# A change to a kernel

A Trainium2 kernel in raw Bass. Each change is traced through the code before it is run; then its result is given, and at the end why.

## The inputs

From the reference program:

~~~python
D_MODEL = 1024
BATCH = 1
SEQ = 512
DEPTH = 2
N_A = DEPTH // 2
N_B = DEPTH - N_A
HG_DK = 128
HG_HEADS = D_MODEL // HG_DK
HG_DV = D_MODEL // HG_HEADS
HG_WIDTH = HG_HEADS * HG_DK
HG_VWIDTH = HG_HEADS * HG_DV
HG_CHUNK = 64
ATT_HD = 64
ATT_QH = D_MODEL // ATT_HD
ATT_KVH = 4
ATT_G = ATT_QH // ATT_KVH
WINDOW = 128
FFN_HIDDEN = -(-8 * D_MODEL // (3 * 256)) * 256
PLE_DIM = 256
DEEPNORM_ALPHA = (2.0 * DEPTH) ** 0.25
DEEPNORM_BETA = (8.0 * DEPTH) ** -0.25
LN_EPS = 1e-5
RMS_EPS = 1e-6
kernel_name = 'yoco_hgrn2_swa_sink_alibi_deepnorm'
_drawn_inputs = setup_inputs
def setup_inputs(seed: int = 0) -> dict:
    key = jax.random.key(seed)
    ks = jax.random.split(key, 24)
    D = D_MODEL
    nrm = lambda k, shape, scale: jax.random.normal(k, shape, jnp.float32) * scale
    kvd = ATT_KVH * ATT_HD
    qd = ATT_QH * ATT_HD
    return {
        'x': nrm(ks[0], (BATCH, SEQ, D), 1.0),
        'p': nrm(ks[1], (DEPTH, BATCH, SEQ, PLE_DIM), 1.0),
        'a_w_in': jnp.concatenate([
            nrm(ks[2], (N_A, D, 2 * HG_WIDTH), D ** -0.5),
            nrm(ks[3], (N_A, D, HG_VWIDTH), D ** -0.5 * DEEPNORM_BETA),
            nrm(ks[4], (N_A, D, HG_VWIDTH), D ** -0.5)], axis=-1),
        'a_lower_bound': nrm(ks[5], (N_A + 1, HG_WIDTH), 0.5),
        'a_norm_gain': 1.0 + nrm(ks[6], (N_A, HG_DV), 0.05),
        'a_w_out': nrm(ks[7], (N_A, HG_VWIDTH, D), HG_VWIDTH ** -0.5 * DEEPNORM_BETA),
        'kv_w': jnp.concatenate([
            nrm(ks[8], (D, kvd), D ** -0.5),
            nrm(ks[9], (D, kvd), D ** -0.5 * DEEPNORM_BETA)], axis=-1),
        'kv_b': nrm(ks[10], (2 * kvd,), 0.02),
        'b_w_q': nrm(ks[11], (N_B, D, qd), D ** -0.5),
        'b_b_q': nrm(ks[12], (N_B, qd), 0.02),
        'b_sinks': nrm(ks[13], (N_B, ATT_QH), 1.0),
        'b_w_out': nrm(ks[14], (N_B, qd, D), qd ** -0.5 * DEEPNORM_BETA),
        'b_b_out': nrm(ks[15], (N_B, D), 0.02),
        'ffn_w_gate_up': nrm(ks[16], (DEPTH, D, 2 * FFN_HIDDEN), D ** -0.5),
        'ffn_w_down': nrm(ks[17], (DEPTH, FFN_HIDDEN, D), FFN_HIDDEN ** -0.5 * DEEPNORM_BETA),
        'ple_w_up': nrm(ks[18], (DEPTH, PLE_DIM, D), PLE_DIM ** -0.5 * DEEPNORM_BETA),
        'ple_w_gate': nrm(ks[19], (DEPTH, D, D), D ** -0.5),
        'ple_b_gate': nrm(ks[20], (DEPTH, D), 0.02),
        'ln_gain': 1.0 + nrm(ks[21], (DEPTH, 3, D), 0.05),
        'ln_bias': nrm(ks[22], (DEPTH, 3, D), 0.02),
    }
def setup_inputs(seed=0):
    import zlib
    import numpy as np
    out = dict(_drawn_inputs(seed))
    spreads = {}
    factors = {'a_lower_bound': 4.652,
     'a_norm_gain': 5.055,
     'kv_b': 8.0,
     'b_b_q': 64.0,
     'b_sinks': 7.24,
     'b_b_out': 4.05,
     'ple_b_gate': 27.74}
    for name, (base, spread) in spreads.items():
        noise = np.random.default_rng([zlib.crc32(name.encode()), seed]).standard_normal(out[name].shape)
        drawn = base * np.exp(spread * noise) if base else spread * noise
        out[name] = __import__('jax').numpy.asarray(drawn.astype(out[name].dtype))
    for name, factor in factors.items():
        out[name] = (out[name] * factor).astype(out[name].dtype)
    return out
~~~

## The kernel

This version passes the check below. Parts that the changes do not touch are left out, as marked.

~~~python
from contextlib import ExitStack
import concourse.bass as bass
from concourse import mybir
F32 = mybir.dt.float32
F32R = mybir.dt.float32r
BF16 = mybir.dt.bfloat16
U16 = mybir.dt.uint16
ALU = mybir.AluOpType
ACT = mybir.ActivationFunctionType
AX_X = mybir.AxisListType.X
P = 128
def yoco_trunk(nc, x_in, p_in, a_w_in, a_lb, a_gain, a_w_out, kv_w, kv_b, w_q, b_q, sinks, w_o, b_o,
               w_gu, w_dn, w_up, w_gate, b_gate, ln_g, ln_b, out):
    S, D = x_in.shape[1:]
    NT = D // P
    TT = S // P
    HEADS = NT
    KVD = kv_w.shape[1] // 2
    KVH, HD = 4, 64
# ... lines 20 to 28 left out
    LEVELS = P.bit_length() - 1
    FT = F // P
    PARTS = [8, 8, FT - 16]
# ... lines 32 to 37 left out
    R_HG = 0
    R_WO = R_HG + HEADS
    at = R_WO + NT // 4
# ... lines 41 to 56 left out
    M_HG, M_GU, M_AT = 0, [[8, 16, 24], [38, 46, 54]], 30
    with ExitStack() as ctx:
# ... lines 59 to 66 left out
        mid_hi = sb("mid_hi", [P, NT, S], F32R)
        mid_lo = sb("mid_lo", [P, NT, S], F32R)
# ... lines 69 to 77 left out
        vec = sb("vec", [P, 160])
        lbs = sb("lbs", [P, 3, HEADS])
# ... lines 80 to 87 left out
        q_t, f_t, k_raw, k_dec, q_dec, g_t = (carve(S) for _ in range(6))
# ... lines 89 to 93 left out
        tot = [f_t] + [carve(S >> l) for l in range(1, LEVELS + 1)]
        o_sq, o_row, o_rms, o_inv, o_n, o_g = (carve(S) for _ in range(6))
        eye_m = carve(S // 2).bitcast(BF16)
        lvl_m = [carve(S // 4).bitcast(BF16) for _ in range(LEVELS)]
# ... lines 98 to 120 left out
        C_LB = C_PG + LAYERS * NT
        C_NG = C_LB + 2 * NT
        N_ALL = C_NG + 1
# ... lines 124 to 135 left out
        mid_ready = sem("mid_ready")
        sq_r, sf_r, sn_r, sg_r, vt_r = (sem(n) for n in ("sig_q", "sig_f", "sig_n", "sig_g", "v_copied"))
        q_r, f_r, k_r, g_r = (sem(n) for n in ("q_ready", "forget_ready", "k_ready", "gate_ready"))
        kd0_r, kd_r, qd_r, tot_r = (sem(n) for n in ("kdec_begun", "kdec_ready", "qdec_ready", "totals"))
        pe_vtr, vrow_r, pe_diag, pe_lvl, a_r = (sem(n) for n in
# ... lines 141 to 143 left out
        osq_r, orow_r, pe_ms, rms_r, oinv_r, on_r, og_r, oh_r = (
# ... lines 145 to 162 left out
        def freed(r):
            return r - (HEADS - 1)
        def x_before(n):
            return NT + 2 * NT * n
        def half(hf):
            return slice(hf * HALF, (hf + 1) * HALF)
        def f32(ap):
            return ap.bitcast(F32)
# ... lines 171 to 178 left out
        def _(sp):
# ... lines 180 to 190 left out
            sp.dma_start(vec_rows[C_LB - N_A:C_NG - N_A, 1, :], a_lb.rearrange("l (t p) -> (l t) p", p=P)
                         ).then_inc(vecs_landed, 16)
            sp.dma_start(vec_rows[C_NG - N_A:N_ALL - N_A, 1, :], a_gain).then_inc(vecs_landed, 16)
            sp.dma_start(x_rows, x_in.rearrange("b (t p) d -> p (b t) d", p=P)).then_inc(rows_landed, 16)
            def load(r, par, u, src, kt):
                s = 2 * par + u
                if not (isinstance(r, int) and r == 0):
# ... lines 198 to 200 left out
            def tile_of(w, n, k0, kt):
                return w[k0 * P:(k0 + kt) * P, bass.ds(n, P)].rearrange("(k p) n -> p k n", p=P)
# ... lines 203 to 212 left out
            with sp.Fori(1, HEADS) as h:
                head_units(h)
            square(R_WO, a_w_out[0])
            for layer in range(LAYERS):
# ... lines 217 to 225 left out
                for part, n in enumerate(PARTS):
                    with sp.Fori(0, n // 2) as i:
# ... lines 228 to 248 left out
        def _(pool):
# ... lines 250 to 256 left out
            for l in range(LEVELS):
                pool.memset(lvl_m[l], 1.0).then_inc(masks, 1)
            pool.wait_ge(masks, 1 + LEVELS)
            pool.affine_select(out=eye_m, in_=eye_m, compare_op=ALU.not_equal, fill=1.0, base=0,
                               pattern=[[0, TT], [-1, P]], channel_multiplier=1).then_inc(masks, 1)
            for l in range(LEVELS):
# ... lines 263 to 265 left out
            pool.wait_ge(masks, 2 + 2 * LEVELS)
            for l in range(LEVELS):
# ... lines 268 to 270 left out
            def head(h):
                pool.wait_ge(k_r, h + 1)
                if not isinstance(h, int):
                    pool.wait_ge(pe_kt, h)
                    pool.wait_ge(st_r, 3 * h)
                for l in range(LEVELS):
                    if l == 0:
                        pool.wait_ge(f_r, h + 1)
                    else:
                        pool.wait_ge(tot_r, LEVELS * h + l)
                    pair = tot[l].rearrange("p (b two) -> p b two", two=2)
                    pool.tensor_tensor(tot[l + 1], pair[:, :, 0], pair[:, :, 1], ALU.mult).then_inc(tot_r, 1)
                    if l == 0:
                        pool.tensor_copy(k_dec, k_raw).then_inc(kd0_r, 1)
            head(0)
            with pool.Fori(1, HEADS) as h:
                head(h)
            def centre(n):
                for hf in range(2):
                    pool.wait_ge(mean_r, 2 * n + hf + 1)
                    for k in range(NT):
                        pool.tensor_tensor(x[:, k, half(hf)], x[:, k, half(hf)], mean[:, half(hf)], ALU.subtract
# ... lines 293 to 312 left out
        def _(act):
            def split_hi(r, par, kt):
                for u in range(2):
                    s = 2 * par + u
                    act.wait_ge(w_landed[s], 16 * (r + 1))
                    if kt > NT:
                        layer = R_PLE.index(r if r in R_PLE else r - 1)
                        act.wait_ge(up_landed[s], 16 * (2 * layer + r - R_PLE[layer] + 1))
                    if not (isinstance(r, int) and r == 0):
                        act.wait_ge(unit_done, 4 * r + 2 * par - 2)
                    act.activation(w_hi[:, s, 0:kt * P], w_raw[:, s, 0:kt * P], ACT.Copy).then_inc(w_hi_ready, 1)
            split_hi(0, 0, NT)
            act.wait_ge(lb_ready, 1)
            act.activation(lbs[:, 0, :], lbs[:, 2, :], ACT.Sigmoid).then_inc(lb_ready, 1)
            for k in range(NT):
                act.wait_ge(x_f32, k + 1)
                act.activation(x_hi[:, k, :], x[:, k, :], ACT.Copy).then_inc(x_hi_ready, 1)
            def embedding_hi(layer):
                for k in range(PT):
                    act.wait_ge(turned, 1 + NT + PT * layer + k + 1)
                    act.activation(pe_hi[:, k, :], bank[:, 4 + k, :], ACT.Copy).then_inc(p_hi_ready, 1)
            embedding_hi(0)
            def project(i):
                act.wait_ge(unit_done, 4 * i + 2)
                act.activation(s_q, bank[:, 0, :], ACT.Sigmoid).then_inc(sq_r, 1)
                act.activation(s_f, bank[:, 1, :], ACT.Sigmoid).then_inc(sf_r, 1)
                act.activation(s_n, bank[:, 1, :], ACT.Sigmoid, scale=-1.0).then_inc(sn_r, 1)
            def project_vg(i):
                act.wait_ge(unit_done, 4 * i + 4)
                act.activation(v_t, bank[:, 2, :], ACT.Copy).then_inc(vt_r, 1)
                act.activation(s_g, bank[:, 3, :], ACT.Sigmoid).then_inc(sg_r, 1)
            def keys(h):
                act.wait_ge(pe_kt, h + 1)
                act.activation(kd_row[:, :, :], bank[:, 6, 0:3 * P].rearrange("p (c k) -> p c k", c=3), ACT.Copy
                               ).then_inc(kt_r, 1)
            def readout(h):
                act.wait_ge(pe_o, h + 1)
                act.activation(o_sq, bank[:, 6, :], ACT.Square).then_inc(osq_r, 1)
                act.activation(o_row, bank[:, 6, :], ACT.Copy).then_inc(orow_r, 1)
                act.wait_ge(pe_ms, h + 1)
                act.activation(o_rms, bank[:, 7, :], ACT.Sqrt, bias=eps_rms).then_inc(rms_r, 1)
            def mixed(h):
                act.wait_ge(og_r, h + 1)
                act.activation(mid_hi[:, bass.ds(h, 1), :].rearrange("p a s -> p (a s)"), o_g, ACT.Copy
                               ).then_inc(oh_r, 1)
            eps_rms = vec[:, N_ALL:N_ALL + 1]
            split_hi(0, 1, NT)
# ... lines 360 to 367 stand in the diff
                project(i)
                keys(i - 1)
                readout(i - 1)
# ... lines 371 to 378 stand in the diff
            def squares(n, r, par):
                pp = 2 * r + par
                if pp == NT // 2 - 1:
                    act.activation(vec[0:1, N_ALL + 1 + n:N_ALL + 2 + n], eps_rms[0:1, :], ACT.Sqrt)
                for u in range(2 if pp < NT // 2 - 1 else 1):
                    j = 2 * pp + u
                    act.wait_ge(y_r, (NT + 1) * n + j + 1)
                    if pp == 1:
                        act.wait_ge(sumsq_r, 6 * n + 1)
                    elif pp > 1:
                        act.wait_ge(sumsq_r, 6 * n + 2 * pp - 2 + u)
                    act.activation(sq[u], x[:, j, :], ACT.Square).then_inc(sq_done, 1)
            def norm(n, take_half=None):
                def last_square(hf):
                    if take_half is not None:
                        take_half(hf)
                    act.wait_ge(y_r, (NT + 1) * n + NT + hf)
                    if hf == 0:
                        act.wait_ge(sumsq_r, 6 * n + 5)
                    act.activation(sq[1][:, half(hf)], x[:, NT - 1, half(hf)], ACT.Square).then_inc(sq_done, 1)
                def deviation(hf):
                    act.wait_ge(mean_r, 2 * n + hf + 1)
                    act.activation(mean_sq[:, half(hf)], mean[:, half(hf)], ACT.Square).then_inc(msq_r, 1)
                    act.wait_ge(var_r, 4 * n + 2 * hf + 2)
                    act.activation(rstd[:, half(hf)], var[:, half(hf)], ACT.Sqrt).then_inc(std_r, 1)
                def apply(hf, ks):
                    for k in ks:
                        c = NT * n + k
                        done = x_before(n) + NT * hf + k + 1
                        act.wait_ge(nrm_r, 2 * NT * n + NT * hf + k + 1)
                        act.activation(x[:, k, half(hf)], x[:, k, half(hf)], ACT.Identity,
                                       scale=vec[:, C_G + c:C_G + c + 1], bias=vec[:, C_B + c:C_B + c + 1]
                                       ).then_inc(x_f32, 1)
                        if n < 3 * LAYERS - 1:
                            act.wait_ge(x_f32, done)
                            act.activation(x_hi[:, k, half(hf)], x[:, k, half(hf)], ACT.Copy
                                           ).then_inc(x_hi_ready, 1)
                last_square(0)
                deviation(0)
                last_square(1)
                apply(0, range(3))
# ... lines 420 to 430 left out
            def hidden(layer, part, i, par):
# ... lines 432 to 436 left out
                act.activation(mid_hi[:, bass.ds(2 * i + par, 1), :].rearrange("p a s -> p (a s)"), hid[par],
# ... lines 438 to 444 left out
            def gate(layer, i, par):
# ... lines 446 to 448 left out
                for u in range(2):
# ... lines 450 to 454 left out
                    act.activation(act_t[u], bank[:, 2 * par + u, :], ACT.Sigmoid, bias=vec[:, c:c + 1]
                                   ).then_inc(gate_r, 1)
            rounds(R_WO, 2, NT, NT, lambda i, par: squares(0, i, par), begun=True)
            norm(0)
            for layer in range(LAYERS):
                if layer == 1:
# ... lines 461 to 463 left out
                    for u in range(2):
                        for side in range(2):
                            at_ = slice(HD * side, HD * side + HD)
                            ins = act.activation(k_pad[at_, 2 * u + side, WIN:], bank[at_, u, :], ACT.Identity,
                                                 bias=vec[at_, C_KV + u:C_KV + u + 1])
# ... lines 469 to 471 left out
                    for u in range(2):
                        act.activation(v_cols[:, u, :], bank[:, 2 + u, :], ACT.Identity,
                                       bias=vec[:, C_KV + 2 + u:C_KV + 3 + u]
                                       ).then_inc(bank_free[1] if u else v_w, 1)
                    for n in range(QH + 3):
# ... lines 477 to 494 left out
                        if n >= 3 and (n - 3) % 2 == 1:
                            t = (n - 3) // 2
                            act.wait_ge(pv_done, 2 * t + 2)
                            act.activation(mid_hi[:, t, :], bank[:, 6, :], ACT.Copy).then_inc(ohi_r, 1)
                    def project_out(i, par):
                        r = R_AO + i
                        for u in range(2):
# ... lines 502 to 507 left out
                            act.activation(act_t[u], bank[:, 2 * par + u, :], ACT.Identity,
                                           bias=vec[:, C_BO + j:C_BO + j + 1]).then_inc(biased, 1)
                        squares(3, i, par)
                    def project_last(hf):
                        if hf == 0:
                            act.wait_ge(y_r, (NT + 1) * 3 + NT - 2)
                        last_tile(act_t[1], hf, R_AO + 1, 3, ACT.Identity, vec[:, C_BO + NT - 1:C_BO + NT]
# ... lines 515 to 518 left out
                for part, n in enumerate(PARTS):
# ... lines 520 to 525 left out
                    with act.Fori(0, n // 2 - 1) as i:
                        gate_up(i, NT)
                    gate_up(n // 2 - 1, n)
                    last = part == len(PARTS) - 1
                    rounds(R_DN[layer][part], 2, n, KMAX if last else NT,
                           lambda i, par: squares(3 * layer + 1, i, par) if last else None)
# ... lines 532 to 535 left out
                def gate_last(hf):
                    c = C_PG + NT * layer + NT - 1
                    last_tile(act_t[1], hf, R_PLE[layer] + 1, 3 * layer + 2, ACT.Sigmoid, vec[:, c:c + 1]
# ... lines 539 to 542 left out
        def _(dve):
            def split_lo(r, par, kt):
                for u in range(2):
                    s = 2 * par + u
                    dve.wait_ge(w_hi_ready, 4 * r + s + 1)
                    dve.tensor_tensor(w_lo[:, s, 0:kt * P], w_raw[:, s, 0:kt * P], f32(w_hi[:, s, 0:kt * P]),
                                      ALU.subtract).then_inc(w_lo_ready, 1)
            dve.memset(vec[:, N_ALL:N_ALL + 1], 1e-6)
            dve.wait_ge(turned, 1)
            dve.tensor_copy(vec[:, 0:N_A], bank[:, 4, 0:N_A])
            dve.tensor_copy(vec[:, N_A:N_ALL], bank[:, 4, P:P + N_ALL - N_A]).then_inc(turn_read, 1)
            dve.wait_ge(turn_read, 1)
            dve.tensor_tensor(lbs[:, 2, :], vec[:, C_LB:C_LB + NT], vec[:, C_LB + NT:C_LB + 2 * NT], ALU.subtract
                              ).then_inc(lb_ready, 1)
            for k in range(NT):
                dve.wait_ge(turned, 2 + k)
                dve.tensor_copy(x[:, k, :], bank[:, 4 + (k + 1) % 4, :]).then_inc(x_f32, 1)
                dve.wait_ge(x_hi_ready, k + 1)
                dve.tensor_tensor(x_lo[:, k, :], x[:, k, :], f32(x_hi[:, k, :]), ALU.subtract).then_inc(x_ready, 1)
            split_lo(0, 0, NT)
            dve.wait_ge(lb_ready, 2)
            dve.tensor_scalar(lbs[:, 1, :], lbs[:, 0, :], -1.0, 1.0, ALU.mult, ALU.add).then_inc(lb_ready, 1)
            def embedding_lo(layer):
                for k in range(PT):
                    dve.wait_ge(p_hi_ready, PT * layer + k + 1)
                    dve.tensor_tensor(pe_lo[:, k, :], bank[:, 4 + k, :], f32(pe_hi[:, k, :]), ALU.subtract
                                      ).then_inc(p_lo_ready, 1)
            embedding_lo(0)
            dve.memset(a_mat, 0.0).then_inc(a_r, 1)
            dve.wait_ge(lb_ready, 3)
            def project(i):
                dve.wait_ge(sq_r, i + 1)
                dve.scalar_tensor_tensor(q_t, bank[:, 0, :], QSCALE, s_q, ALU.mult, ALU.mult).then_inc(q_r, 1)
                dve.wait_ge(sf_r, i + 1)
                dve.tensor_scalar(f_t, s_f, lbs[:, 1, bass.ds(i, 1)], lbs[:, 0, bass.ds(i, 1)], ALU.mult, ALU.add
                                  ).then_inc(f_r, 1)
                dve.wait_ge(sn_r, i + 1)
                dve.tensor_scalar(k_raw, s_n, lbs[:, 1, bass.ds(i, 1)], None, ALU.mult).then_inc(k_r, 1)
            def gate_of(i):
                dve.wait_ge(sg_r, i + 1)
                dve.tensor_tensor(g_t, bank[:, 3, :], s_g, ALU.mult).then_inc(g_r, 1)
            def query(i):
# ... lines 585 to 591 stand in the diff
                dve.wait_ge(kd0_r, h + 1)
                for l in range(LEVELS):
                    dve.wait_ge(pe_lvl, LEVELS * h + l + 1)
                    dve.wait_ge(a_r, (LEVELS + 1) * h + l + 2)
                    if l:
                        dve.wait_ge(tot_r, LEVELS * h + l)
                        dve.wait_ge(kd_r, LEVELS * h + l)
                    dve.wait_ge(qd_r, (LEVELS + 1) * h + l + 1)
                    dve.tensor_tensor(second(q_dec, l), second(q_dec, l), totals(l, 0), ALU.mult).then_inc(qd_r, 1)
                    dve.tensor_tensor(first(k_dec, l), first(k_dec, l), totals(l, 1), ALU.mult).then_inc(kd_r, 1)
# ... lines 602 to 607 stand in the diff
                term = bank[:, 7, 0:3 * P].rearrange("p (c v) -> p c v", c=3)
                dve.tensor_copy(state[:, 0, :], term[:, 0, :]).then_inc(st_r, 1)
                for c in (1, 2):
# ... lines 611 to 654 stand in the diff
                us = range(2 if pp < NT // 2 - 1 else 1)
                dve.wait_ge(y_r, (NT + 1) * n + j + len(us))
                if pp == 0:
                    dve.tensor_tensor(sum_y, x[:, 0, :], x[:, 1, :], ALU.add).then_inc(sumy_r, 1)
                    dve.wait_ge(sq_done, (NT + 1) * n + 2)
                    dve.tensor_tensor(sum_sq, sq[0], sq[1], ALU.add).then_inc(sumsq_r, 1)
                else:
                    for u in us:
                        dve.wait_ge(sumy_r, 6 * n + 2 * pp - 1 + u)
                        dve.tensor_tensor(sum_y, sum_y, x[:, j + u, :], ALU.add).then_inc(sumy_r, 1)
                    for u in us:
                        dve.wait_ge(sq_done, (NT + 1) * n + j + u + 1)
                        dve.wait_ge(sumsq_r, 6 * n + 2 * pp - 1 + u)
                        dve.tensor_tensor(sum_sq, sum_sq, sq[u], ALU.add).then_inc(sumsq_r, 1)
            def free_bank(par):
                dve.engine_nop().then_inc(bank_free[par], 1)
            def norm(n, take_half):
                def moments(hf):
                    at_ = half(hf)
                    dve.wait_ge(stat_mm, 2 * n + hf + 1)
                    dve.tensor_copy(mean[:, at_], bank[:, 6 + hf, 0:HALF]).then_inc(mean_r, 1)
                    dve.wait_ge(msq_r, 2 * n + hf + 1)
                    dve.tensor_tensor(var[:, at_], bank[:, 6 + hf, HALF:S], mean_sq[:, at_], ALU.subtract
                                      ).then_inc(var_r, 1)
                    dve.wait_ge(var_r, 4 * n + 2 * hf + 1)
                    dve.tensor_scalar(var[:, at_], var[:, at_], 0.0, 1e-5, ALU.max, ALU.add).then_inc(var_r, 1)
                def invert(hf):
                    dve.wait_ge(std_r, 2 * n + hf + 1)
                    dve.reciprocal(rstd[:, half(hf)], rstd[:, half(hf)]).then_inc(rstd_r, 1)
                    dve.wait_ge(rstd_r, 2 * n + hf + 1)
                def low(hf, k):
                    if n < 3 * LAYERS - 1:
                        dve.wait_ge(x_hi_ready, x_before(n) + NT * hf + k + 1)
                        dve.tensor_tensor(x_lo[:, k, half(hf)], x[:, k, half(hf)], f32(x_hi[:, k, half(hf)]),
                                          ALU.subtract).then_inc(x_ready, 1)
                def scale(hf, k):
                    dve.wait_ge(cen_r, 2 * NT * n + NT * hf + k + 1)
                    dve.tensor_tensor(x[:, k, half(hf)], x[:, k, half(hf)], rstd[:, half(hf)], ALU.mult
                                      ).then_inc(nrm_r, 1)
                take_half(0)
                moments(0)
# ... lines 696 to 712 left out
            def rounds(r0, n, kt, next_kt, take, begun=False):
                for i in range(n):
                    if i or not begun:
                        split_lo(r0 + i, 1, kt)
                    take(i, 0)
                    if next_kt is not None or i < n - 1:
                        split_lo(r0 + i + 1, 0, kt if i < n - 1 else next_kt)
                    take(i, 1)
            def add_to_stream(n, r0, scale, final):
                def take(i, par):
                    r = r0 + i
                    for u in range(2):
# ... lines 725 to 728 left out
                        ins = dve.scalar_tensor_tensor(x[:, j, :], x[:, j, :], scale, bank[:, 2 * par + u, :],
                                                       ALU.mult, ALU.add)
# ... lines 731 to 739 left out
            def add_half(n, r, scale):
                def take(hf):
# ... lines 742 to 745 left out
                    at_ = x[:, NT - 1, half(hf)]
                    dve.scalar_tensor_tensor(at_, at_, scale, bank[:, 3 if hf == 0 else 0, 0:HALF],
                                             ALU.mult, ALU.add).then_inc(y_r, 1)
                return take
            def hidden(layer, part, i, par):
# ... lines 751 to 753 left out
                dve.tensor_tensor(hid[par], bank[:, 2 * par + 1, :], act_t[par], ALU.mult
                                  ).then_inc(bank_free[par], 1)
                dve.wait_ge(hhi_r[layer], n + 1)
                at_ = bass.ds(2 * i + par, 1)
                dve.tensor_tensor(mid_lo[:, at_, :].rearrange("p a s -> p (a s)"), hid[par],
                                  f32(mid_hi[:, at_, :]).rearrange("p a s -> p (a s)"), ALU.subtract
                                  ).then_inc(mid_ready, 1)
            rounds(R_WO, 2, NT, NT, add_to_stream(0, R_WO, ALPHA, True), begun=True)
            norm(0, add_half(0, R_WO + 1, ALPHA))
            for layer in range(LAYERS):
                if layer == 1:
                    split_lo(R_KV, 1, NT)
# ... lines 766 to 771 left out
                    split_lo(R_Q, 0, NT)
# ... lines 773 to 778 left out
                    def query_tile(j):
                        dve.wait_ge(unit_done, 4 * R_Q + j + 1)
                        dve.tensor_scalar(q_s[j % 2], bank[:, 7, :], vec[:, C_BQ + j:C_BQ + j + 1], ASCALE,
                                          ALU.add, ALU.mult).then_inc(q_ok, 1)
# ... lines 783 to 785 left out
                    for n in range(QH + 3):
                        b = n % 2
                        if n in SPLIT_AT:
                            split_lo(R_Q + SPLIT_AT[n] // 2, SPLIT_AT[n] % 2, NT)
                        if n < QH:
# ... lines 791 to 794 left out
                            dve.scalar_tensor_tensor(scores[b].rearrange("p b s -> p (b s)"), dist, -slope,
                                                     bank[:, 2 * b:2 * b + 2, :].rearrange("p a s -> p (a s)"),
                                                     ALU.mult, ALU.add).then_inc(sc_r, 1)
# ... lines 798 to 800 left out
                            dve.tensor_scalar(stat[:, b, 1, :], stat[:, b, 0, :], sink[:, n:n + 1], -1.0,
                                              ALU.max, ALU.mult).then_inc(nmx_r, 1)
# ... lines 803 to 808 left out
                        if 1 <= n <= QH:
# ... lines 810 to 814 left out
                            dve.reciprocal(stat[:, c, 4, :], stat[:, c, 3, :]).then_inc(rden_r, 1)
                            dve.wait_ge(rden_r, m + 1)
                            for blk in range(TT):
                                ins = dve.tensor_scalar(scores[c][:, blk, :], scores[c][:, blk, :],
                                                        stat[:, c, 4, blk:blk + 1], None, ALU.mult)
                            ins.then_inc(p_r, 1)
                        if n >= 3 and (n - 3) % 2 == 1:
                            t = (n - 3) // 2
                            dve.wait_ge(ohi_r, t + 1)
                            dve.tensor_tensor(mid_lo[:, t, :], bank[:, 6, :], f32(mid_hi[:, t, :]),
                                              ALU.subtract).then_inc(mid_ready, 1)
                        if n % 2 == 0 and n // 2 + 1 < NT:
                            query_tile(n // 2 + 1)
                    def project_out(i, par):
                        for u in range(2):
# ... lines 830 to 833 left out
                            dve.scalar_tensor_tensor(x[:, j, :], x[:, j, :], ALPHA, act_t[u], ALU.mult, ALU.add
# ... lines 835 to 838 left out
                    def project_last(hf):
                        dve.wait_ge(biased, NT + hf)
                        at_ = x[:, NT - 1, half(hf)]
                        dve.scalar_tensor_tensor(at_, at_, ALPHA, act_t[1][:, half(hf)], ALU.mult, ALU.add
# ... lines 843 to 846 left out
                for part, n in enumerate(PARTS):
                    r = R_GU[layer][part]
                    def gate_up(i, next_kt):
                        split_lo(r + i, 1, NT)
                        hidden(layer, part, i, 0)
                        split_lo(r + i + 1, 0, next_kt)
                        hidden(layer, part, i, 1)
                    with dve.Fori(0, n // 2 - 1) as i:
                        gate_up(i, NT)
                    gate_up(n // 2 - 1, n)
                    last = part == len(PARTS) - 1
                    rounds(R_DN[layer][part], 2, n, KMAX if last else NT,
                           add_to_stream(3 * layer + 1, R_DN[layer][part], ALPHA if part == 0 else 1.0, last))
                norm(3 * layer + 1, add_half(3 * layer + 1, R_DN[layer][-1] + 1, 1.0))
                def embed(i, par):
                    for u in range(2):
# ... lines 863 to 866 left out
                        ins = dve.tensor_tensor(hid[u], bank[:, 4 + u, :], act_t[u], ALU.mult)
# ... lines 868 to 873 left out
                    for u in range(2):
# ... lines 875 to 877 left out
                        dve.scalar_tensor_tensor(x[:, j, :], x[:, j, :], ALPHA, hid[u], ALU.mult, ALU.add
                                                 ).then_inc(y_r, 1)
                    sums(3 * layer + 2, i, par)
                def embed_last(hf):
                    dve.wait_ge(gate_r, (NT + 1) * layer + NT + hf)
                    dve.tensor_tensor(hid[1][:, half(hf)], bank[:, 5 if hf == 0 else 1, 0:HALF],
                                      act_t[1][:, half(hf)], ALU.mult).then_inc(up_r, 1)
                    dve.wait_ge(up_r, 3 * layer + 2 + hf)
                    at_ = x[:, NT - 1, half(hf)]
                    dve.scalar_tensor_tensor(at_, at_, ALPHA, hid[1][:, half(hf)], ALU.mult, ALU.add
# ... lines 888 to 895 left out
        def _(pe):
            def product(to, s, k, hi, lo, start, stop):
                cols = slice(k * P, (k + 1) * P)
# ... lines 899 to 901 left out
            def free(r, par, taken=None):
                if taken is not None:
                    pe.wait_ge(taken, r)
                elif not isinstance(r, int) or r > 0:
                    pe.wait_ge(bank_free[par], freed(r))
            def pair(r, par, kt, hi, lo, ready, base, also=None, taken=None, ks=None):
                for k in range(kt) if ks is None else ks:
                    if k == 0:
                        free(r, par, taken)
                    if ready is not None:
                        pe.wait_ge(ready, base + k + 1)
                    for u in range(2):
                        s = 2 * par + u
                        if k == 0:
                            pe.wait_ge(w_lo_ready, 4 * r + s + 1)
                        ins = product(bank[:, s, :], s, k, hi[:, k, :], lo[:, k, :], k == 0, k == kt - 1)
                        if k == kt - 1:
                            ins.then_inc(unit_done, 1)
                    if also is not None:
                        also(k)
# ... lines 922 to 937 left out
            def statistics(n, hf):
                at_, to = half(hf), bank[:, 6 + hf, :]
                pe.wait_ge(sumy_r, 6 * n + 6)
                pe.matmul(to[:, 0:HALF], ones_d[:, :], sum_y[:, at_], start=True, stop=False)
                pe.wait_ge(y_r, (NT + 1) * n + NT + hf)
                pe.matmul(to[:, 0:HALF], ones_d[:, :], x[:, NT - 1, at_], start=False, stop=True)
                pe.wait_ge(sumsq_r, 6 * n + 6)
                pe.matmul(to[:, HALF:S], ones_d[:, :], sum_sq[:, at_], start=True, stop=False)
                pe.wait_ge(sq_done, (NT + 1) * n + NT + hf)
                pe.matmul(to[:, HALF:S], ones_d[:, :], sq[1][:, at_], start=False, stop=True
                          ).then_inc(stat_mm, 1)
            def closing(r, kt, hi, lo, ready, base, n, up=False):
                whole = slice(0, S)
# ... lines 951 to 1002 left out
            def recur(h, step):
                if step == 1:
# ... lines 1005 to 1008 left out
                    pe.wait_ge(k_r, h + 1)
                    pe.wait_ge(q_r, h + 1)
                    for c in range(TT):
                        at_ = slice(c * P, (c + 1) * P)
                        ins = pe.matmul(bank[:, 7, at_], k_raw[:, at_], q_t[:, at_], start=True, stop=True)
                    ins.then_inc(pe_diag, 1)
                elif 2 <= step <= LEVELS + 1:
                    l = step - 2
                    pe.wait_ge(qd_r, (LEVELS + 1) * h + l + 1)
                    if l == 0:
                        pe.wait_ge(kd0_r, h + 1)
                    else:
                        pe.wait_ge(kd_r, LEVELS * h + l)
                    pe.wait_ge(a_r, (LEVELS + 1) * h + (l + 1 if l >= 2 else 1))
                    for c in range(TT):
                        at_ = slice(c * P, (c + 1) * P)
                        ins = pe.matmul(bank[:, 4 + l % 2, c * 64:(c + 1) * 64].rearrange(
                            "p (b r) -> p b r", r=1 << l), k_dec[:, at_], second(q_dec[:, at_], l),
                            start=True, stop=True)
                    ins.then_inc(pe_lvl, 1)
                elif step == LEVELS + 2:
                    pe.wait_ge(kd_r, LEVELS * h + LEVELS)
                    pe.wait_ge(vrow_r, h + 1)
                    for c in range(3):
                        ins = pe.transpose(bank[:, 6, c * P:(c + 1) * P], k_dec[:, c * P:(c + 1) * P], ident[:, :])
                    ins.then_inc(pe_kt, 1)
                elif step == LEVELS + 4:
                    pe.wait_ge(kt_r, h + 1)
                    pe.wait_ge(a_r, (LEVELS + 1) * h + 2)
                    for c in range(3):
                        ins = pe.matmul(bank[:, 7, c * P:(c + 1) * P], kd_row[:, c, :], v_row[:, c, :],
                                        start=True, stop=True)
                    ins.then_inc(pe_ds, 1)
                elif step == LEVELS + 6:
                    pe.wait_ge(a_r, (LEVELS + 1) * (h + 1) + 1)
                    pe.wait_ge(qd_r, (LEVELS + 1) * (h + 1))
                    pe.wait_ge(st_r, 3 * h + 3)
                    for c in range(TT):
                        at_ = slice(c * P, (c + 1) * P)
                        ins = pe.matmul(bank[:, 6, at_], v_row[:, c, :], a_mat[:, at_], start=True, stop=c == 0)
                        if c:
                            ins = pe.matmul(bank[:, 6, at_], state[:, c - 1, :], q_dec[:, at_],
                                            start=False, stop=True)
                    ins.then_inc(pe_o, 1)
                elif step == LEVELS + 7:
                    pe.wait_ge(osq_r, h + 1)
                    pe.matmul(bank[:, 7, :], ones_v[:, :], o_sq, start=True, stop=True).then_inc(pe_ms, 1)
            pair(0, 0, NT, x_hi, x_lo, x_ready, 0)
            pair(0, 1, NT, x_hi, x_lo, x_ready, 0)
            with pe.Fori(1, HEADS) as i:
                h = i - 1
# ... lines 1060 to 1067 stand in the diff
            def rounds(r0, n, kt, hi, lo, ready, base):
                if n:
                    with pe.Fori(r0, r0 + n) as r:
                        pair(r, 0, kt, hi, lo, ready, base)
                        pair(r, 1, kt, hi, lo, ready, base)
            pair(R_WO + 1, 0, NT, mid_hi, mid_lo, None, 0)
            closing(R_WO + 1, NT, mid_hi, mid_lo, None, 0, 0)
            for layer in range(LAYERS):
                if layer == 1:
                    opening(R_KV, 2)
                    pair(R_KV, 1, NT, x_hi, x_lo, None, 0)
                    pe.wait_ge(v_w, 1)
                    pe.wait_ge(bank_free[1], freed(R_KV + 1))
                    for blk in range(TT):
                        for u in range(2):
                            at_ = (blk % 2) * KVD + u * P
                            ins = pe.transpose(bank[:, 4 + blk // 2, at_:at_ + P],
                                               v_cols[:, u, blk * P:(blk + 1) * P], ident[:, :])
                    ins.then_inc(v_turn, 1)
                    def query_tile(j, ks):
                        for k in ks:
                            if k == 0:
                                pe.wait_ge(w_lo_ready, 4 * R_Q + j + 1)
                                if j:
                                    pe.wait_ge(q_ok, j)
                            ins = product(bank[:, 7, :], j % 4, k, x_hi[:, k, :], x_lo[:, k, :],
                                          k == 0, k == NT - 1)
                        if NT - 1 in ks:
                            ins.then_inc(unit_done, 1)
                    def scores_of(n):
                        b, g = n % 2, n // G
                        rows = slice(HD * (n % 2), HD * (n % 2) + HD)
                        pe.wait_ge(q_ok, n // 2 + 1)
                        if n == 0:
                            pe.wait_ge(k_ok, KVH)
                        if n >= 2:
                            pe.wait_ge(sc_r, n - 1)
                        for blk in range(TT):
                            ins = pe.matmul(bank[:, 2 * b + blk // 2, (blk % 2) * 2 * WIN:(blk % 2 + 1) * 2 * WIN],
                                            q_s[n // 2 % 2][rows, blk * P:(blk + 1) * P],
                                            k_pad[rows, g, blk * WIN:(blk + 2) * WIN], start=True, stop=True)
                        ins.then_inc(s_done, 1)
# ... lines 1110 to 1112 left out
                    scores_of(0)
                    for n in range(QH + 2):
                        if n + 1 < QH:
                            scores_of(n + 1)
                        if 1 <= n <= QH:
# ... lines 1118 to 1124 left out
                            for blk in range(TT):
                                for side in range(2):
                                    at_ = (blk % 2) * 2 * P + side * P
                                    ins = pe.transpose(bank[:, 4 + blk // 2, at_:at_ + P],
# ... lines 1129 to 1133 left out
                        if 2 <= n:
                            m = n - 2
                            kvh, t = m // G, m // 2
                            rows = slice(HD * (m % 2), HD * (m % 2) + HD)
                            vs = slice(HD * kvh, HD * kvh + HD)
                            pe.wait_ge(pta_r, m + 1)
                            pe.wait_ge(ptb_r, m + 1)
                            if t >= 1:
                                pe.wait_ge(mid_ready, M_AT + t)
# ... lines 1143 to 1149 left out
                    rounds(R_AO, 1, NT, mid_hi, mid_lo, mid_ready, M_AT)
                    pair(R_AO + 1, 0, NT, mid_hi, mid_lo, None, 0)
                    closing(R_AO + 1, NT, mid_hi, mid_lo, None, 0, 3)
                for part, n in enumerate(PARTS):
                    r = R_GU[layer][part]
                    if part == 0:
                        opening(r, 3 * layer)
                        pair(r, 1, NT, x_hi, x_lo, None, 0)
                    rounds(r + (part == 0), n // 2 - (part == 0), NT, x_hi, x_lo, None, 0)
                    r, base = R_DN[layer][part], M_GU[layer][part]
                    if part < len(PARTS) - 1:
                        rounds(r, 2, n, mid_hi, mid_lo, mid_ready, base)
                    else:
                        rounds(r, 1, n, mid_hi, mid_lo, mid_ready, base)
                        pair(r + 1, 0, n, mid_hi, mid_lo, None, 0)
                        closing(r + 1, n, mid_hi, mid_lo, None, 0, 3 * layer + 1)
                n = 3 * layer + 2
                for pp in range(NT // 2 - 1):
# ... lines 1168 to 1179 left out
                    for u in range(2):
                        up_product(bank[:, 4 + u, :], 2 * par + u, slice(0, S)).then_inc(unit_done, 1)
# ... lines 1182 to 1209 left out
~~~

## The check

Each version is built for the chip and then run in the instruction-level simulator with its race detector on. The run must end, and the outputs must be finite and agree with the reference within bounds. A version can fail by a data race, a semaphore race, a deadlock, NaN or inf, wrong values, a read of memory that it has not written, or a refusal by the build. The simulator fills memory that was never written with NaN and refuses most reads of bytes that still belong to an earlier tile.

## Change 1, to the kernel above

~~~diff
--- before.py
+++ after.py
@@ -360,8 +360,10 @@
             split_hi(1, 0, NT)
             project(0)
             project_vg(0)
-            with act.Fori(1, HEADS) as i:
+            def head(i):
                 split_hi(i, 1, NT)
+                if not (isinstance(i, int) and i == 1):
+                    mixed(i - 2)
                 split_hi(i + 1, 0, NT)
                 act.wait_ge(q_r, i)
                 act.wait_ge(k_r, i)
@@ -371,8 +373,11 @@
                 act.wait_ge(pe_vtr, i)
                 act.wait_ge(g_r, i)
                 project_vg(i)
-                mixed(i - 1)
+            head(1)
+            with act.Fori(2, HEADS) as i:
+                head(i)
             split_hi(R_WO, 1, NT)
+            mixed(HEADS - 2)
             keys(HEADS - 1)
             readout(HEADS - 1)
             mixed(HEADS - 1)
@@ -585,7 +590,7 @@
                 dve.wait_ge(q_r, i + 1)
                 dve.wait_ge(f_r, i + 1)
                 dve.tensor_tensor(q_dec, q_t, f_t, ALU.mult).then_inc(qd_r, 1)
-            def scores_of(h):
+            def scores_of(h, read_before):
                 dve.wait_ge(pe_diag, h + 1)
                 dve.tensor_copy(v_row[:, :, :].rearrange("p c v -> p (c v)"), bank[:, 6, :]).then_inc(vrow_r, 1)
                 dve.copy_predicated(a_mat, eye_m.bitcast(U16), bank[:, 7, :]).then_inc(a_r, 1)
@@ -602,6 +607,10 @@
                     shape = "p (b r) -> p b r"
                     dve.copy_predicated(second(a_mat, l), lvl_m[l].bitcast(U16).rearrange(shape, r=1 << l),
                                         bank[:, 4 + l % 2, 0:S // 2].rearrange(shape, r=1 << l)).then_inc(a_r, 1)
+                    if read_before:
+                        readout(h - 1, l)
+                    if l == LEVELS - 1:
+                        gate_of(h)
             def states(h):
                 dve.wait_ge(pe_ds, h + 1)
                 dve.wait_ge(tot_r, LEVELS * h + LEVELS)
@@ -611,44 +620,50 @@
                     dve.wait_ge(st_r, 3 * h + c)
                     dve.scalar_tensor_tensor(state[:, c, :], state[:, c - 1, :], tot[LEVELS][:, c:c + 1],
                                              term[:, c, :], ALU.mult, ALU.add).then_inc(st_r, 1)
-            def readout(h):
-                dve.wait_ge(rms_r, h + 1)
-                dve.reciprocal(o_inv, o_rms).then_inc(oinv_r, 1)
-                dve.wait_ge(oinv_r, h + 1)
-                dve.tensor_tensor(o_n, o_row, o_inv, ALU.mult).then_inc(on_r, 1)
-                dve.wait_ge(on_r, h + 1)
-                dve.scalar_tensor_tensor(o_g, o_n, vec[:, C_NG:C_NG + 1], g_t, ALU.mult, ALU.mult
-                                         ).then_inc(og_r, 1)
-                dve.wait_ge(oh_r, h + 1)
-                at_ = bass.ds(h, 1)
-                dve.tensor_tensor(mid_lo[:, at_, :].rearrange("p a s -> p (a s)"), o_g,
-                                  f32(mid_hi[:, at_, :]).rearrange("p a s -> p (a s)"), ALU.subtract
-                                  ).then_inc(mid_ready, 1)
+            def readout(h, piece):
+                if piece < 4:
+                    if piece == 0:
+                        dve.wait_ge(rms_r, h + 1)
+                    at_ = slice(piece * P, (piece + 1) * P)
+                    dve.reciprocal(o_inv[:, at_], o_rms[:, at_]).then_inc(oinv_r, 1)
+                elif piece == 4:
+                    dve.wait_ge(oinv_r, 4 * h + 4)
+                    dve.tensor_tensor(o_n, o_row, o_inv, ALU.mult).then_inc(on_r, 1)
+                elif piece == 5:
+                    dve.wait_ge(on_r, h + 1)
+                    dve.scalar_tensor_tensor(o_g, o_n, vec[:, C_NG:C_NG + 1], g_t, ALU.mult, ALU.mult
+                                             ).then_inc(og_r, 1)
+                else:
+                    dve.wait_ge(oh_r, h + 1)
+                    at_ = bass.ds(h, 1)
+                    dve.tensor_tensor(mid_lo[:, at_, :].rearrange("p a s -> p (a s)"), o_g,
+                                      f32(mid_hi[:, at_, :]).rearrange("p a s -> p (a s)"), ALU.subtract
+                                      ).then_inc(mid_ready, 1)
             split_lo(0, 1, NT)
             dve.wait_ge(masks, 2 + 3 * LEVELS)
             split_lo(1, 0, NT)
             project(0)
             query(0)
-            gate_of(0)
-            with dve.Fori(1, HEADS) as i:
+            def head(i):
                 split_lo(i, 1, NT)
-                scores_of(i - 1)
+                scores_of(i - 1, not (isinstance(i, int) and i == 1))
                 split_lo(i + 1, 0, NT)
-                dve.wait_ge(pe_diag, i)
                 project(i)
                 states(i - 1)
                 dve.wait_ge(pe_o, i)
                 query(i)
-                readout(i - 1)
-                gate_of(i)
+            head(1)
+            with dve.Fori(2, HEADS) as i:
+                head(i)
             dve.wait_ge(k_r, HEADS)
             dve.engine_nop().then_inc(bank_free[0], 1)
+            split_lo(R_WO, 1, NT)
+            scores_of(HEADS - 1, True)
             dve.wait_ge(g_r, HEADS)
             dve.engine_nop().then_inc(bank_free[1], 1)
-            split_lo(R_WO, 1, NT)
-            scores_of(HEADS - 1)
             states(HEADS - 1)
-            readout(HEADS - 1)
+            for piece in range(LEVELS):
+                readout(HEADS - 1, piece)
             def sums(n, i, par):
                 pp = 2 * i + par
                 j = 2 * pp
@@ -1060,8 +1075,10 @@
                 pair(i, 0, NT, x_hi, x_lo, None, 0, lambda k: recur(h, k), k_r)
                 pair(i, 1, NT, x_hi, x_lo, None, 0, lambda k: recur(h, NT + k), g_r)
             last = HEADS - 1
-            pair(R_WO, 0, NT, mid_hi, mid_lo, mid_ready, M_HG, lambda k: recur(last, k), ks=range(last))
-            pair(R_WO, 1, NT, mid_hi, mid_lo, mid_ready, M_HG, lambda k: recur(last, last + k), ks=range(last))
+            steps = [(0, range(last - 1), 0), (1, range(last - 1), last - 1), (0, [last - 1], last - 1),
+                     (1, [last - 1], last)]
+            for par, ks, first_step in steps:
+                pair(R_WO, par, NT, mid_hi, mid_lo, mid_ready, M_HG, lambda k: recur(last, first_step + k), ks=ks)
             recur(last, 2 * last)
             pair(R_WO, 0, NT, mid_hi, mid_lo, mid_ready, M_HG, ks=[last])
             pair(R_WO, 1, NT, mid_hi, mid_lo, mid_ready, M_HG, ks=[last])
~~~

### Trace

1. Hunks in the diff's order.
   - ACT loop: the body becomes `head(i)`. `mixed(i - 2)` moves between the two `split_hi` calls (og_r, oh_r, mid_hi, o_g). Trip 1 is peeled off, and `mixed(HEADS - 2)` follows `split_hi(R_WO, 1, NT)`.
   - DVE `scores_of(h, read_before)`: inside the level loop it calls `readout(h - 1, l)`, and at `l == LEVELS - 1` it calls `gate_of(h)` (g_t, bank 3, g_r).
   - DVE `readout`: cut into seven pieces. oinv_r now counts four per head.
   - DVE driver: the early `gate_of(0)`, the end-of-trip `gate_of(i)` and `dve.wait_ge(pe_diag, i)` go. `bank_free[1]` is now raised after `scores_of(HEADS - 1, True)`.
   - PE tail: the two `R_WO` pairs become four segments.

2. Constants. P = 128 gives `LEVELS = P.bit_length() - 1` = 7. D = 1024 gives NT = HEADS = 8. The loop in `scores_of` runs l = 0..6, so pieces 0..6 are all issued and `gate_of` comes with l = 6.

3. ACT `mixed(i - 2)`. At i = 2 it waits `og_r` >= 1, which is piece 5 of `readout(0)` inside DVE `scores_of(1)`. Does that need a later ACT instruction? Piece 0 waits `rms_r` >= 1, which ACT raised in `head(1)` by `readout(0)`. DVE's `split_lo(2, 1, NT)` needs `split_hi(2, 1, NT)`, which ACT issues before `mixed(0)`. `split_hi(3, 0, NT)` stands behind `mixed(0)`, while DVE's `split_lo(3, 0, NT)` stands behind `scores_of(1)`. By itself this placement forms no cycle.

4. Readout pieces. Pieces 0..3 cover columns 0..511 of o_inv and raise oinv_r four times. Piece 4 waits `4 * h + 4`, so for h = 0 it waits 4, which matches. Piece 5 waits `on_r` >= h + 1, and piece 6 waits `oh_r` >= h + 1. The counts agree. g_t of head h - 1 is read at piece 5, before `gate_of(h)` overwrites it at l = 6. That order on DVE explains why the gate was placed so late.

5. Gate placement: who waits for g_r? PE issues `pair(i, 1, NT, x_hi, x_lo, None, 0, lambda k: recur(h, NT + k), g_r)`. With k = 0, `free(r, par, taken)` runs first and does `pe.wait_ge(taken, r)`, that is g_r >= i. At i = 1 this is g_r >= 1. The wait protects bank 3, which `gate_of(0)` reads and the pair overwrites. The only increment of g_r is in `gate_of`.
   - Before the change, `gate_of(0)` ran ahead of the DVE loop.
   - After it, the first `gate_of` is inside `scores_of(0, False)` at l = 6.

6. What does DVE need to arrive there? The l = 6 trip begins with `dve.wait_ge(pe_lvl, LEVELS * h + l + 1)`, that is pe_lvl >= 7 for h = 0. PE raises pe_lvl once per step with `2 <= step <= LEVELS + 1`, and `l = step - 2`. `pair(1, 0, ...)` runs `recur(0, k)` for k = 0..7:
   - steps 0 and 1 give no pe_lvl;
   - steps 2..7 give six increments, levels 0..5, so pe_lvl = 6.
   
   The seventh increment is step 8. It belongs to `pair(1, 1, ...)`, through `recur(h, NT + k)` at k = 0. `also(k)` is called after the products of that k, and so after `free`.

7. Could another path lift pe_lvl to 7 or g_r to 1? In PE program order, `pe.wait_ge(g_r, 1)` stands before step 8, and a sequencer wait holds the stream behind it. The lines left out in `recur` belong to the branch `step == 1`, not to the level branch. ACT also waits on g_r, in `act.wait_ge(g_r, i)`, and raises nothing there. The `copy_predicated` and `gate_of` calls stand in the loop body, after the wait on pe_lvl. So PE waits for g_r >= 1, held at 0, while DVE waits for pe_lvl >= 7, held at 6. Each needs the other, and no timing enters.

8. Does DVE get as far as l = 6? Level 5 needs pe_lvl >= 6 (step 7 in pair(1, 0)), tot_r >= 5 from Pool, kd_r and qd_r from the previous level, and a_r >= 7, all raised in order. `pair(1, 0)` waits for k_r >= 1, from `project(0)`, which runs before `head(1)`. For trip 1 `read_before` is false, so no readout piece intervenes. The cycle is reached in the first trip of the head recurrence. A middle trip i = 4 would have the same shape: g_r >= 4 against pe_lvl >= 28, with 27 available.

9. Tail. The segments run steps 0..5, 6..11, 12 and 13, and `recur(last, 14)` follows, so the step numbers are complete. `pair(R_WO, 1)` at k = 0 waits `bank_free[1]` >= freed(8) = 1. That increment now follows all of `scores_of(7, True)`, whose l = 4 wait needs step 6, issued after the `bank_free[1]` wait. This repeats the same cycle, but execution does not get there. Without `dve.wait_ge(pe_diag, i)`, `project` is still preceded by `scores_of`, which waits `pe_diag` for the same head, so that removal closes.

10. Weighing. The readout split, the ACT placement and the step numbering hold. The gate placement makes PE and DVE wait on each other at head 0 on every schedule, before any output is written. It removes no ordering on bank 3; it asks for the release too late. The forecast is a deadlock, with g_r at 0 and pe_lvl at 6.

Verdict before the run: it deadlocks (chance of passing: 3 in 100).

### Result

The version deadlocked.

~~~text
DeadlockException: Deadlock detected!
simulate(): machine quiescent with 10 timeline(s) still parked — deadlock:
  Core 0: PE waits for DVE, DVE waits for PE.
  The program has branches, so an instruction said to be still to come may never run.
  Core 0: PE is stuck at I-5169 (RegisterAlu, just before kernel.py:914): gate_ready (Sem138) is 0 and must be >= 1. DVE I-2667 (TensorTensor, kernel.py:588) would add 1, but comes 5 instructions after I-2661, where DVE is stuck; 2 more instructions would add to it.
  Core 0: DVE is stuck at I-2661 (EventSemaphore, just before kernel.py:605): level_done (Sem146) is 6 and must be >= 7. PE I-5079 (Matmult, kernel.py:1040) adds 1 on each pass of its loop, and PE is stuck in that loop at I-5169; 13 more instructions would add to it.
  Core 0: ACT is stuck at I-861 (Activation, kernel.py:346): k_turned (Sem148) is 0 and must be >= 1. PE I-5203 (Matmult, kernel.py:1048) would add 1, but comes 25 instructions after I-5169, where PE is stuck; 1 more instruction would add to it.
  Core 0: SP is stuck at I-9524 (FusedRegOps, just before kernel.py:199): w_lo_ready (Sem109) is 8 a
~~~

## Trying a fix

Steps 6 and 7 found it: PE holds at gate_ready 0, which only `gate_of` raises, while DVE needs level_done 7 and has 6. Step 9's tail cycle is the same slip. The gate needs step 7's level at most; the tail must issue step 8 before `bank_free[1]` is awaited.

~~~diff
--- before.py
+++ after.py
@@ -610,5 +610,7 @@
                     if read_before:
                         readout(h - 1, l)
-                    if l == LEVELS - 1:
+                    if l == LEVELS - 2:
+                        if read_before:
+                            dve.wait_ge(og_r, h)
                         gate_of(h)
             def states(h):
@@ -1076,7 +1078,10 @@
                 pair(i, 1, NT, x_hi, x_lo, None, 0, lambda k: recur(h, NT + k), g_r)
             last = HEADS - 1
-            steps = [(0, range(last - 1), 0), (1, range(last - 1), last - 1), (0, [last - 1], last - 1),
-                     (1, [last - 1], last)]
+            steps = [(0, range(last - 1), 0), (1, range(3), last + 2), (1, range(3, last - 1), 2 * last),
+                     (0, [last - 1], last - 1), (1, [last - 1], last)]
             for par, ks, first_step in steps:
+                if first_step == last + 2:
+                    for step in range(last - 1, last + 2):
+                        recur(last, step)
                 pair(R_WO, par, NT, mid_hi, mid_lo, mid_ready, M_HG, lambda k: recur(last, first_step + k), ks=ks)
             recur(last, 2 * last)
~~~

At l = 5 the gate follows piece 5, the last reader of the old g_t, and needs only pe_lvl 6 of the head, given by step 7. The `og_r` wait orders that read before the overwrite. In the tail, steps 6 to 8 run before the `bank_free[1]` wait, then 9 to 11, 12, 13 and 14; steps 17 to 19 match no branch. The remaining risk is a race in the new readout order or in left-out lines, hidden until now. Chance of passing: 77 in 100.

The patched version passed the check.

The run confirms that both waits now close and that no race hid behind them; the patched version was not run on a chip. It cures the fault and keeps the late gate. It gives up the products between steps 6, 7 and 8 in the tail. Step 8 has to come first in the tail because the patch keeps the raise of `bank_free[1]` behind `scores_of(HEADS - 1, True)`; a raise right after the gate at l = 5 would ask only for step 7. No run tested the `og_r` wait or the tail hunk alone.

## Why change 1 failed

The rule comes from the code: a release must not stand behind a wait whose signal comes after the wait for that release. Before the change, `gate_of(0)` ran ahead of the DVE loop and `gate_of(i)` closed each trip, while in the tail `bank_free[1]` was raised ahead of `scores_of(HEADS - 1)`.

A chip would very likely hang too (not run): the cycle needs no timing, and the Trainium skill's "Debugging Trainium Hangs" lists unsatisfiable semaphore waits as a cause.

The trace in hindsight. Steps 5 and 6 decided it, and both hold.

Step 7 set aside the unprinted lines of `step == 1`, and the message confirms that PE's matmul of the level branch is the awaited source.

Step 9's tail cycle recounts: `bank_free[1]` >= 1 stands before step 6, while the l = 4 wait at h = 7 needs that step's increment. The failing run stopped earlier, so it did not show the tail. The patched version does not have this cycle, because it issues steps 6 to 8 before that wait.

To carry over. When a release such as `g_r` is moved into a loop that waits on the other engine, count the increments that engine can issue before its own wait for that release, in the first trip and again in the peeled tail.
